# A change to a kernel

A Trainium2 kernel in raw Bass. Each change is traced through the code before it is run; then its result is given, and at the end why.

## The inputs

From the reference program:

~~~python
D_MODEL = 2048
BATCH = 1
SEQ = 512
DEPTH = 2
ROPE_THETA = 10000.0
ROPE_DIM = 64
Q_BLOCK = 128
NORM_EPS = 1e-6
NEG_INF = -1e30
DA_HEADS = 4
DA_QK_DIM = 64
DA_V_DIM = 128
DA_WIDTH = DA_HEADS * DA_V_DIM
DA_SUBLN_EPS = 1e-5
SW_HEADS = 16
SW_KV_HEADS = 2
SW_HEAD_DIM = 64
SW_WINDOW = 128
SW_WIDTH = SW_HEADS * SW_HEAD_DIM
SW_KV_WIDTH = SW_KV_HEADS * SW_HEAD_DIM
MLA_HEADS = 4
MLA_NOPE_DIM = 128
MLA_ROPE_DIM = 64
MLA_V_DIM = 128
MLA_Q_RANK = 512
MLA_KV_RANK = 512
MLA_WIDTH = MLA_HEADS * MLA_V_DIM
D_MIX = DA_WIDTH + SW_WIDTH + MLA_WIDTH
IN_SPLITS = (
    2 * DA_HEADS * DA_QK_DIM, 2 * DA_HEADS * DA_QK_DIM, DA_WIDTH, DA_WIDTH,
    SW_WIDTH, SW_KV_WIDTH, SW_KV_WIDTH, SW_WIDTH,
    MLA_Q_RANK, MLA_KV_RANK, MLA_ROPE_DIM, MLA_WIDTH,
)
D_IN = 5952
DEPTH_2 = 1
D_MIX_2 = D_MODEL
POOL_WIDTH = D_MIX_2 // 2
SSM_WIDTH = D_MIX_2 - POOL_WIDTH
POOL_WINDOWS = (2, 4, 8, 16)
N_POOL_GROUPS = len(POOL_WINDOWS)
POOL_GROUP = POOL_WIDTH // N_POOL_GROUPS
def setup_inputs(seed=0):
    out = dict(first_inputs(seed))
    for name, value in second_inputs(seed + 1).items():
        if name != "x":
            out[name + "_2"] = value
    return out
def setup_inputs(seed=0):
    import zlib
    import numpy as np
    out = dict(_drawn_inputs(seed))
    spreads = {}
    factors = {'diff_subln_w': 2.817,
     'sink_logits': 4.522,
     'mla_q_norm_w': 8.0,
     'mla_kv_norm_w': 8.0,
     'norm_gain_2': 8.0,
     'pool_scale_2': 23.295,
     'a_re_2': 64.0,
     'a_im_2': 62.968,
     'log_dt_2': 64.0,
     'b_re_2': 64.0,
     'b_im_2': 64.0,
     'c_re_2': 64.0,
     'c_im_2': 64.0,
     'final_gain_2': 7.711,
     'p_2': 8.0,
     'w_ple_2': 8.0,
     'w_ple_gate_2': 8.0}
    for name, (base, spread) in spreads.items():
        noise = np.random.default_rng([zlib.crc32(name.encode()), seed]).standard_normal(out[name].shape)
        drawn = base * np.exp(spread * noise) if base else spread * noise
        out[name] = __import__('jax').numpy.asarray(drawn.astype(out[name].dtype))
    for name, factor in factors.items():
        out[name] = (out[name] * factor).astype(out[name].dtype)
    return out
~~~

## The kernel

This version passes the check below. Parts that the changes do not touch are left out, as marked.

~~~python
from contextlib import ExitStack
import numpy as np
import concourse.bass as bass
from concourse import mybir
F32 = mybir.dt.float32
F32R = mybir.dt.float32r
BF16 = mybir.dt.bfloat16
I32 = mybir.dt.int32
ALU = mybir.AluOpType
ACT = mybir.ActivationFunctionType
AX = mybir.AxisListType.X
P = 128
T = 512
TT = T // P
D = 2048
KT = D // P
LAYERS = 2
# ... lines 18 to 118 left out
        self.eng, self.sem, self.n, self.i, self.per = eng, sem, 0, None, 0
    def link(self, ins):
        ins.then_inc(self.sem, 1)
        self.n += 1
        self.eng.wait_ge(self.sem, self.n if self.i is None else self.i * self.per + self.n)
# ... lines 124 to 134 left out
def build_program(nc, x, positions, w_in, w_uq, w_ukv, w_out, p_2, w_in_2, w_pool_2, w_glu_2, w_out_2, w_ple_2,
                  w_ple_gate_2, params, ssm_params, consts, out):
    at, UNITS, ROUNDS = plan_units()
    with ExitStack() as ctx:
        def sb(name, shape, dt=F32):
            return ctx.enter_context(nc.sbuf_tensor(name, shape, dt))
        def sem(name):
            return ctx.enter_context(nc.semaphore(name))
        act_hi = sb("act_hi", [P, KT, T], F32R)
        act_lo = sb("act_lo", [P, KT, T], F32R)
        with nc.sbuf_tensor("tiles_r", [P, KT, T], F32R) as tiles_r:
# ... lines 146 to 150 left out
        with nc.sbuf_tensor("gates_b", [P, 8, T], F32) as gates_b:
# ... lines 152 to 154 left out
        with nc.sbuf_tensor("att_r", [P, 9216], F32R) as att_r:
            pass
        att = sb("att", [P, 9216])
# ... lines 158 to 161 left out
        ones = sb("ones", [P, P])
# ... lines 163 to 169 left out
        pos_i, angle, turns = att[:, 8192:8704].bitcast(I32), att[:, 8192:8704], att[:, 8704:9216]
        prob = [att[:, 0:1024], att[:, 1024:2048], att[:, 8192:9216]]
        prob_t = att[:, 2048:4096].rearrange("p (b n) -> p b n", b=2)
        k_dup = att[:, 4096:5120].rearrange("p (g n) -> p g n", g=2)
        v_b = att[:, 5120:5632].rearrange("p (t n) -> p t n", t=4)
        k_b = att[:, 5632:6144]
        gate = att[:, 6144:7168].rearrange("p (f n) -> p f n", f=2)
        tanh_g = att[:, 7168:8192].rearrange("p (f n) -> p f n", f=2)
        sq = att[:, 8192:9216].rearrange("p (f n) -> p f n", f=2)
        rstd_lat = sq[:, 1]
        rot = [att[:, T * b:T * b + T] for b in range(4)]
        wide = att[:, 0:8192].rearrange("p (k n) -> p k n", k=KT)
# ... lines 182 to 192 left out
        b_st = att[:, 0:2048].rearrange("p (k r n) -> p k r n", k=8, r=2)
        c_st = att[:, 2048:4096].rearrange("p (k r n) -> p k r n", k=8, r=2)
        cs_sn = [(att[:, 4096:4608], att[:, 4608:5120]), (cos_t[:], sin_t[:])]
        s_buf = [(att[:, 5120:5632], att[:, 5632:6144]), (att[:, 7168:7680], att[:, 7680:8192])]
        z_re, z_im = att[:, 6144:6656], att[:, 6656:7168]
        chunk_no = cst[:, 452:452 + CHUNKS]
        gate_raw = att[:, 8192:9216].rearrange("p (f n) -> p f n", f=2)
        gate2, tanh2 = att[:, 8192:8704], att[:, 8704:9216]
        p_feat = att[:, 8192:9216].rearrange("p (k n) -> p k n", k=2)
        ab_st = tiles_flat[:, 0:2048].rearrange("p (k r n) -> p k r n", k=8, r=2)
        ca_st = tiles_flat[:, 2048:4096].rearrange("p (k r n) -> p k r n", k=8, r=2)
        cb_st = cst[:, 128:384].rearrange("p (k n) -> p k n", k=8)
        gates_p = att[:, 4096:8192].rearrange("p (k n) -> p k n", k=8)
        tanh_s = [cos_t, sin_t]
        gates_s = att[:, 0:4096].rearrange("p (k n) -> p k n", k=8)
        wide_flat = att[:, 0:8192]
        scol = sb("scol", [P, 7, 32])
        def qk_high(k):
            return sub_hi[:, k] if k < 4 else sub_lo[:, k - 4]
        def wide_slot(w, slot):
            return w[:, slot].rearrange("p k n -> p (k n)").rearrange("p (k n) -> p k n", k=2)
# ... lines 214 to 219 stand in the diff
        def other_rows(h):
            return own_rows(h + 1)
        SSM_AT = 4096
        b_raw = att[:, SSM_AT:SSM_AT + 1024].rearrange("p (r k c) -> p r k c", r=2, k=32)
        c_raw = att[:, SSM_AT + 1024:SSM_AT + 3072].rearrange("p (r k d n) -> p r k d n", r=2, k=8, d=2)
        pole_in = sin_t[:, 0:POLE_COLS].rearrange("p (r k) -> p r k", r=3)
        pole_tmp = cos_t[:, 0:160].rearrange("p (r k) -> p r k", r=5)
        bd = tiles_flat[:, 0:2048].rearrange("p (r k n) -> p r k n", r=2, k=8)
        lre, ang, sn, tmp, den = (pole_tmp[:, k] for k in range(5))
        half_sin, f_hi, f_lo, q_re, q_im, n_re, n_im = (scol[:, k] for k in range(7))
        are, aim, mag = pole_in[:, 0], pole_in[:, 1], lre
        STEPS = 16
        def units_by(m):
            return 4 + 2 * (m + 1)
        gemm_ps = ctx.enter_context(nc.psum_tensor("gemm_ps", [P, 2, T], F32))
        s_ps = ctx.enter_context(nc.psum_tensor("s_ps", [P, 2, T], F32))
        to_ps = ctx.enter_context(nc.psum_tensor("to_ps", [P, 4, T], F32))
        t_ps, o_ps = to_ps[:, 0:2], to_ps[:, 2:4]
        a_scores = [s_ps[:, :, :], to_ps[:, 1:3]]
# ... lines 239 to 254 left out
        eps_set, last_sq = sem("eps_set"), sem("last_sq")
        busy_set, busy_done = sem("busy_set"), sem("busy_done")
        inv_ready, spread_done = sem("inv_ready"), sem("spread_done")
        rcol_tp, rcol_done = sem("rcol_tp"), sem("rcol_done")
        lat_in, lat_hi, lat_ready = sem("lat_in"), sem("lat_hi"), sem("lat_ready")
        rope_mm, roped = sem("rope_mm"), sem("roped")
        c_rope_hi, c_rope_ready = sem("c_rope_hi"), sem("c_rope_ready")
        c_nope_hi, c_nope_ready = sem("c_nope_hi"), sem("c_nope_ready")
        rot_in = [sem(f"rot_in{b}") for b in range(4)]
        gate_tanh, gate_done, gate_out = sem("gate_tanh"), sem("gate_done"), sem("gate_out")
        gates_in, x_back, x_out = sem("gates_in"), sem("x_back"), [sem(f"x_out{c}") for c in range(3)]
        xnew = sem("xnew")
        scores, shifted, maxed, exped, normed = (sem(k) for k in ("scores", "shifted", "maxed", "exped", "normed"))
        p_tp, p_copied, pv_done, o_taken = (sem(k) for k in ("p_tp", "p_copied", "pv_done", "o_taken"))
        kv_dup = sem("kv_dup")
        kv_taken, v_tp, v_in = sem("kv_taken"), sem("v_tp"), sem("v_in")
        ple_taken = sem("ple_taken")
# ... lines 272 to 277 stand in the diff
        ahead_mm, ahead_taken, ahead_out, ahead_back = (sem(k) for k in (
            "ahead_mm", "ahead_taken", "ahead_out", "ahead_back"))
        poles_in, ssm_in, ssm_tp, ssm_tpc = sem("poles_in"), sem("ssm_in"), sem("ssm_tp"), sem("ssm_tpc")
        ssm_exp, ssm_e0 = sem("ssm_exp"), sem("ssm_e0")
        turns_done, ang_done, trig_done, bu_done = (sem(k) for k in (
            "turns_done", "ang_done", "trig_done", "bu_done"))
        state_done, ssm_y = sem("state_done"), sem("ssm_y")
        gelu_y, gelu_sq, gelu_in, gelu_tanh, gelu_done = (sem(k) for k in (
            "gelu_y", "gelu_sq", "gelu_in", "gelu_tanh", "gelu_done"))
        g_ready, gates_back, gates_scaled = sem("g_ready"), sem("gates_back"), sem("gates_scaled")
        pool_ready, pool_hi, pool_split = sem("pool_ready"), sem("pool_hi"), sem("pool_split")
        pool_in = sem("pool_in")
        p_in, pt_hi, pt_ready = sem("p_in"), sem("pt_hi"), sem("pt_ready")
        wp_taken, pleg_tanh = sem("wp_taken"), sem("pleg_tanh")
        fin_gained, pool_scaled = sem("fin_gained"), sem("pool_scaled")
        fin_in, fin_scaled, fin_out = sem("fin_in"), sem("fin_scaled"), sem("fin_out")
        NORMS = {}
# ... lines 295 to 337 left out
        def _(sp):
# ... lines 339 to 365 left out
            for l in range(LAYERS):
# ... lines 367 to 371 left out
                for j in range(4):
                    slot_free(u0 + j)
                    for half in range(2):
                        load(None, j, w_raw[:, j, :, half * 64:half * 64 + 64],
# ... lines 376 to 445 left out
            def glu_load(r):
                for j in range(2):
                    u = u0 + glu_unit(r, j)
                    slot_free(u)
                    for half in range(2):
                        c = r * 128 + 1024 - half * 1024
                        load(None, u % RING, w_raw[:, u % RING, :, half * 128:half * 128 + 128],
# ... lines 453 to 482 left out
            for l in range(LAYERS):
                for c in range(2):
                    for f in range(2):
                        sp.dma_start(wide[:, 8 + 4 * l + 2 * c + f].rearrange("p (k n) -> p k n", k=2),
# ... lines 487 to 500 left out
        def _(pool):
            pool.nop().then_inc(wlo_done, RING)
            with pool.Fori(0, UNITS // RING) as i:
                for s in range(RING):
                    for half in range(2):
                        k = slice(2 * half, 2 * half + 2)
                        pool.wait_ge(whi_done, i * (2 * RING) + (2 * s + half + 1))
                        ins = pool.tensor_tensor(w_lo[:, s, k], w_raw[:, s, k], w_hi[:, s, k].bitcast(F32), ALU.subtract)
# ... lines 509 to 513 left out
        def _(act):
            own = Chain(act, act_own)
            split_to = [0]
            def split_one(u, slot, turn):
                act.wait_ge(raw_in[slot], turn * 32 + 32)
                act.wait_ge(mm_done, u * 2 + 2)
                for k in range(0, UK, 2):
                    act.copy(w_hi[:, slot, k:k + 2], w_raw[:, slot, k:k + 2]).then_inc(whi_done, 1)
# ... lines 522 to 562 left out
            def exp_step(l, br, m):
# ... lines 564 to 576 left out
                else:
                    nk = (qb + 1) * 128
                    for c in range(2 if br == "A" else 1):
                        src = s_ps[:, n % 2, 0:nk] if br == "C" else a_scores[n % 2][:, c, 0:nk]
# ... lines 581 to 584 left out
            def pt_step(l, br, m):
# ... lines 586 to 590 left out
                if br == "B":
                    v = t_ps[:, :, :].rearrange("p a (s k q) -> p (a s) k q", s=2, k=2)
                    o = prob_t[:, b, :].rearrange("p (a k q) -> p a k q", a=4, k=2)
                    if qb:
                        act.copy(prob_t[:, b, :], t_ps[:, :, :].rearrange("p a n -> p (a n)")).then_inc(p_copied, 1)
                    else:
                        act.copy(o[:, :, 1], v[:, :, 1]).then_inc(p_copied, 1)
                else:
                    nk = (qb + 1) * 128
                    act.copy(prob_t[:, b, 0:nk], t_ps[:, 0, 0:nk]).then_inc(p_copied, 1)
# ... lines 601 to 608 left out
            def nope_split(l, h):
                act.wait_ge(mm_done, unit_end(("ukv", l), 4))
                act.wait_ge(c_rope_ready, 5 * l + 1)
                act.copy(sub_hi[:, h], tiles[:, 12 + h]).then_inc(c_nope_hi, 1)
                act.copy(sub_lo[:, h], tiles[:, h]).then_inc(c_nope_hi, 1)
            def qk_split(l, i):
# ... lines 615 to 617 left out
                act.copy(qk_high(ROPE_A[i]), tiles[:, ROPE_A[i]]).then_inc(qk_hi, 1)
# ... lines 619 to 648 left out
            def raw_out(key, first, pairs_out):
                for r in range(pairs_out):
                    for f in range(2):
                        act.wait_ge(mm_done, unit_end(key, 6 + r) + f + 1)
                        act.copy(tiles[:, first + 2 * r + f], (gemm_ps, s_ps)[r][:, f, :]).then_inc(bank_taken[f], 1)
# ... lines 654 to 660 left out
            def split_x0(c):
# ... lines 662 to 664 left out
                for kt in range(4 * c, 4 * c + 4):
                    act.activation(act_hi[:, kt], tiles[:, kt], ACT.Copy, scale=C("pre", kt)).then_inc(hi_done, 1)
                    act.activation(wide[:, kt], tiles[:, kt], ACT.Square).then_inc(sq_done, 1)
# ... lines 668 to 686 left out
            for l in range(LAYERS):
                through(("ckv", l), 4)
                root(f"cq{l}")
                for kt in range(4):
# ... lines 691 to 693 left out
                    act.copy(sub_hi[:, kt], tiles[:, 4 + kt]).then_inc(lat_hi, 1)
# ... lines 695 to 703 left out
                for kt in range(4):
                    act.wait_ge(lat_in, 8 * l + 4 + kt + 1)
                    act.wait_ge(mm_done, unit_end(("uq", l), 4))
                    act.copy(sub_hi[:, kt], tiles[:, kt]).then_inc(lat_hi, 1)
# ... lines 708 to 714 left out
                for h in range(2):
                    act.copy(q_stack[own_rows(h), h], tiles[own_rows(h), 9]).then_inc(c_rope_hi, 1)
                through(("ukv", l), 2)
                act.wait_ge(roped, l * ROPE_N + ROPES["C"] + 3)
                act.copy(tiles_r[:, KR_HI], tiles[:, 8]).then_inc(c_rope_hi, 1)
                for h in range(2, 4):
                    act.copy(q_stack[own_rows(h), h], tiles[own_rows(h), 10]).then_inc(c_rope_hi, 1)
                through(("ukv", l), 4)
                attention(l, "C", ("bg0", l), g + 2)
                through(("av", l), 2)
                for i in range(4):
                    qk_split(l, i)
                through(("av", l), 6)
                for i in range(4, 7):
                    qk_split(l, i)
                through(("av", l), 8)
                attention(l, "A", ("cg", l), g + 4)
# ... lines 732 to 737 stand in the diff
                through(("bq", l), 12)
                attention(l, "B", ("ag", l), g + 6)
                act.wait_ge(pv_done, ATT_ITEMS * (l + 1))
                act.wait_ge(gate_done, 2 * (g + 8))
                act.wait_ge(normed, ATT_ITEMS * (l + 1))
                act.wait_ge(p_copied, ATT_ITEMS * (l + 1))
                act.wait_ge(y_ready, Y_GATED * (l + 1))
                if l:
                    for s in x_out:
                        act.wait_ge(s, 16 * l)
                act.dma_start(wide, x_dram[:, :, :] if l else x).then_inc(x_back, 16)
                act.dma_start(gates_b[:, 4:6, :], p_2[:, :, :]).then_inc(ahead_in, 16)
                act.dma_start(gates_b[:, 6:8, :], w_ple_2[0].rearrange("(k p) f -> p k f", p=P)
                              [:, :, 1024 + 512 * l:1536 + 512 * l]).then_inc(ahead_in, 16)
                if l == LAYERS - 1:
                    act.wait_ge(roped, LAYERS * ROPE_N)
# ... lines 754 to 764 left out
                for i in range(4):
                    act.copy(sub_hi[:, i], gates_b[:, 4 + i]).then_inc(ahead_hi, 1)
# ... lines 767 to 774 left out
                def ahead_take(c):
                    act.wait_ge(ahead_mm, 4 * l + 2 * c + 2)
                    for f in range(2):
                        act.copy(gates_b[:, 2 + 4 * f:4 + 4 * f, 256 * c:256 * c + 256],
                                 (s_ps, t_ps)[c][:, f, :].rearrange("p (k n) -> p k n", k=2)).then_inc(ahead_taken, 1)
                ahead_take(0)
                through(("wo", l), 32)
                for kt in range(KT):
# ... lines 783 to 792 left out
                    act.activation(wide[:, kt], tiles[:, kt], ACT.Square).then_inc(sq_done, 1)
                    if kt % 4 == 3 and kt > 4:
                        split_until(at[("cq", 1) if l == 0 else ("si", 0)][0] + {7: 6, 11: 8, 15: 12}[kt])
                    if kt in (7, 11, 15):
                        part = slice(0 if kt == 7 else kt - 3, kt + 1)
                        act.dma_start(x_dram[:, part, :], tiles[:, part, :]).then_inc(x_out[kt // 4 - 1], 16)
                if l == LAYERS - 1:
                    act.wait_ge(sq_sum, 6 * l + 6)
                    act.dma_start(att[:, SSM_AT:SSM_AT + SSM_COLS],
# ... lines 802 to 833 left out
            def gates_out(r):
# ... lines 835 to 837 left out
                for f in range(2):
                    act.wait_ge(mm_done, unit_end(("sg", 0), 4 * r + 3) + f + 1)
                    act.copy(gate_raw[:, f], gemm_ps[:, f, :]).then_inc(bank_taken[f], 1)
# ... lines 841 to 874 left out
            act.dma_start(att[:, 0:8192].rearrange("p (k n) -> p k n", k=KT), gate_dram[:, :, :]).then_inc(gates_back, 16)
# ... lines 876 to 882 left out
            def pool_split_hi(r):
                for k in range(2):
# ... lines 885 to 887 left out
                    act.copy(sub_hi[:, 2 * (r % 2) + k], tiles[:, 2 * GROUPS[r] + k]).then_inc(pool_hi, 1)
# ... lines 889 to 941 left out
            act.dma_start(wide, x_dram[:, :, :]).then_inc(x_back, 16)
# ... lines 943 to 945 left out
            for k in range(2):
                act.copy(sub_hi[:, k], p_feat[:, k]).then_inc(pt_hi, 1)
            through(("wo2", 0), 34)
            act.wait_ge(mm_done, unit_end(("wo2", 0), 34))
            for kt in range(KT):
                act.wait_ge(bank_taken[kt % 2], at[("wo2", 0)][1] + kt // 2 + 2)
                act.copy(act_hi[:, kt], tiles[:, kt]).then_inc(hi_done, 1)
# ... lines 953 to 983 left out
            act.copy(sin_t[:], s_ps[:, 0, :]).then_inc(fin_gained, 1)
# ... lines 985 to 987 left out
        def _(dve):
# ... lines 989 to 997 left out
            def lo_part(version, kt, scale, place=None):
                slot = kt if place is None else place
                dve.wait_ge(hi_done, VERS[version] + slot + 1)
                if scale is None:
                    ins = tt(act_lo[:, slot], tiles[:, kt], act_hi[:, slot].bitcast(F32), ALU.subtract)
                else:
                    ins = stt(act_lo[:, slot], tiles[:, kt], scale, act_hi[:, slot].bitcast(F32), ALU.mult, ALU.subtract)
# ... lines 1005 to 1033 left out
            def latent(l, which, first, gain):
                n0 = 8 * l + 4 * which
                for kt in range(5):
# ... lines 1037 to 1039 left out
                    if kt:
                        dve.wait_ge(lat_hi, n0 + kt)
                        tt(sub_lo[:, kt - 1], tiles[:, first + kt - 1], sub_hi[:, kt - 1].bitcast(F32),
                           ALU.subtract).then_inc(lat_ready, 1)
# ... lines 1044 to 1062 left out
            def rope(l, br, views, first=0):
                for k, t in enumerate(views, first):
# ... lines 1065 to 1070 left out
                    own.mark(tt(t_ps[:, n % 2, :], t_ps[:, n % 2, :] if swapped else rot[n % 4], sin_t[:], ALU.mult))
                    own.link(tt(t, t, cos_t[:], ALU.mult))
                    tt(t, t, t_ps[:, n % 2, :], ALU.add).then_inc(roped, 1)
            def max_step(l, br, m):
# ... lines 1075 to 1080 left out
                if br == "B":
                    w0 = 0 if qb else 128
                    dve.wait_ge(p_tp, n - 2)
                    for j in range(4):
                        last = dve.tensor_tensor_reduce(prob[n % 3][:, 256 * j + w0:256 * j + 256],
                                                        s_ps[:, j // 2, j % 2 * 256 + w0:j % 2 * 256 + 256],
# ... lines 1087 to 1094 left out
                else:
                    nk, nc_ = (qb + 1) * 128, 2 if br == "A" else 1
                    src = s_ps[:, n % 2:n % 2 + 1, 0:nk] if br == "C" else a_scores[n % 2][:, :, 0:nk]
                    own.link(dve.reduce_max(sm[:, 0:nc_], src, AX))
                    ts(sm[:, 4:4 + nc_], sm[:, 0:nc_], -SCALE[br], None, ALU.mult).then_inc(maxed, 1)
            def norm_step(l, br, m):
# ... lines 1101 to 1112 left out
                elif br == "A":
                    own.link(dve.reciprocal(sm[:, 20:22], sm[:, 8:10]))
                    own.link(ts(p1, p1, sm[:, 21:22], C("lam", l), ALU.mult, ALU.mult))
                    stt(p0, p0, sm[:, 20:21], p1, ALU.mult, ALU.subtract).then_inc(normed, 1)
# ... lines 1117 to 1131 left out
            def nope_low(l, h):
                for kt, high, n in ((12 + h, sub_hi, 2 * h - 1), (h, sub_lo, 2 * h)):
                    dve.wait_ge(c_nope_hi, 6 * l + n)
                    tt(tiles_r[:, kt], tiles[:, kt], high[:, h].bitcast(F32), ALU.subtract).then_inc(c_nope_ready, 1)
            def qk_low(l, i):
                k = ROPE_A[i]
                dve.wait_ge(qk_hi, 8 * l + i + 1)
                tt(tiles_r[:, k], tiles[:, k], qk_high(k).bitcast(F32), ALU.subtract).then_inc(qk_ready, 1)
# ... lines 1140 to 1171 left out
            dve.memset(ones[:], 1.0)
# ... lines 1173 to 1208 left out
            def lambdas():
                dve.wait_ge(lam_exp, 1)
                own.link(tt(C("lam", 0, 2), C("elam", 0, 2), C("elam", 2, 2), ALU.subtract))
                for l in range(LAYERS):
                    own.link(ts(C("lam", l), C("lam", l), LAM_INIT[l], None, ALU.add))
            def pole_angles():
# ... lines 1215 to 1226 left out
                own.link(tt(f_lo, tmp, f_hi, ALU.subtract))
# ... lines 1228 to 1232 left out
            def pole_inputs():
# ... lines 1234 to 1246 left out
                own.link(tt(q_im, q_im, tmp, ALU.subtract))
                own.link(ts(n_re, n_re, 1.0, None, ALU.add))
                own.link(tt(q_im, q_im, den, ALU.mult))
            for l in range(LAYERS):
# ... lines 1251 to 1260 left out
                take(1, tiles[:, 8], ps=t_ps)
                for r in range(2):
# ... lines 1263 to 1265 left out
                    if r == 0:
# ... lines 1267 to 1269 left out
                        dve.tensor_copy(C("rcol", 0, 4), t_ps[:, 0, :].rearrange("p (t n) -> p t n", t=4)[:, :, 0])\
# ... lines 1271 to 1297 left out
                tt(tiles_r[:, KR_LO], tiles[:, 8], tiles_r[:, KR_HI].bitcast(F32), ALU.subtract).then_inc(c_rope_ready, 1)
                for h in range(4):
                    if h == 2:
                        dve.wait_ge(c_rope_hi, 5 * l + 5)
                    tt(q_stack[other_rows(h), h], tiles[own_rows(h), 9 + h // 2], q_stack[own_rows(h), h].bitcast(F32),
                       ALU.subtract).then_inc(c_rope_ready, 1)
                for b, ps in enumerate((s_ps, o_ps)):
# ... lines 1305 to 1314 left out
                def av_take(b):
                    round_done(("av", l), 7, b)
                    for t in range(2):
                        ins = ts(tiles[:, 8 + 2 * b + t], (s_ps, o_ps)[b][:, t, :], C("rcol", 2 * b + t), None, ALU.mult)
                    ins.then_inc(bank_taken[b], 1)
                rope(l, "A", [tiles[:, k] for k in ROPE_A[0:5]])
                for i in range(4):
                    qk_low(l, i)
                rope(l, "A", [tiles[:, k] for k in ROPE_A[5:7]], 5)
                for i in range(4, 7):
                    qk_low(l, i)
                av_take(0)
                rope(l, "A", [tiles[:, ROPE_A[7]]], 7)
                av_take(1)
                attention(l, "A", ("cg", l), g + 4)
                dve.wait_ge(o_taken, 12 * l + 8)
                y4 = tiles[:, 0:4]
# ... lines 1332 to 1337 stand in the diff
                             1.0 / 128, SUB_EPS, ALU.mult, ALU.add)
                ins.then_inc(sub_var, 1)
                for f in range(2):
                    round_done(("bq0", l), 3, f)
                    take(f, tiles[:, 4 + f])
                dve.wait_ge(sub_sqrt, l + 1)
                own.link(dve.reciprocal(att[:, 2048:4096], att[:, 2048:4096]))
                own.link(stt(y4, y4, C("sub", l), att[:, 2048:4096].rearrange("p (k n) -> p k n", k=4),
                             ALU.mult, ALU.mult))
                for f, dst in enumerate((k_b, v_feat)):
                    round_done(("bkv", l), 3, f)
                    tt(dst, o_ps[:, f, :], rstd[:], ALU.mult).then_inc(kv_taken, 1)
                def bq_take(r):
                    for f in range(2):
                        round_done(("bq", l), 4 * r + 3, f)
                        take(f, tiles[:, 6 + 2 * r + f])
                bq_take(0)
# ... lines 1355 to 1360 left out
                for gg in range(2):
                    for half in range(2):
                        ins = dve.tensor_copy(k_dup[64 * half:64 * half + 64, gg], k_b[64 * gg:64 * gg + 64])
# ... lines 1364 to 1372 left out
                for first, count in ((0, 2), (2, 2), (4, 3)):
# ... lines 1374 to 1383 left out
                    if first == 2:
                        for i in range(4):
                            dve.wait_ge(ahead_hi, 4 * l + i + 1)
                            tt(sub_lo[:, i], gates_b[:, 4 + i], sub_hi[:, i].bitcast(F32),
                               ALU.subtract).then_inc(ahead_ready, 1)
# ... lines 1389 to 1399 left out
                for kt in range(KT + 2):
                    if kt < KT:
                        if kt >= 14:
                            dve.wait_ge(bank_taken[kt % 2], at[("wo", l)][1] + 9)
                        if kt:
                            dve.wait_ge(xnew, KT * l + kt)
                        own.link(tt(o_ps[:, 1, :], tiles[:, kt], o_ps[:, 0, :], ALU.mult))
                        stt(tiles[:, kt], o_ps[:, 1, :], C("post", 16 * l + kt), wide[:, kt],
                            ALU.mult, ALU.add).then_inc(xnew, 1)
                    if 1 <= kt <= KT:
                        dve.wait_ge(xnew, KT * l + kt)
                        lo_part(f"x{l + 1}", kt - 1, pre[kt - 1])
                    if 10 <= kt < 16:
                        dve.wait_ge(sq_done, KT * (l + 1) + kt - 1)
                        if kt > 10:
                            dve.wait_ge(sq_sum, 6 * l + kt - 10)
                        tt(wide[:, 7], wide[:, 7], wide[:, kt - 2], ALU.add).then_inc(sq_sum, 1)
                dve.wait_ge(sq_sum, 6 * (l + 1))
                own.link(tt(wide_flat[:, 0:4 * T], wide_flat[:, 0:4 * T], wide_flat[:, 4 * T:8 * T], ALU.add))
                own.link(tt(wide_flat[:, 0:2 * T], wide_flat[:, 0:2 * T], wide_flat[:, 2 * T:4 * T], ALU.add))
# ... lines 1420 to 1425 stand in the diff
                for f in range(2):
                    round_done(("si", 0), 6 + r if r < 2 else 4 * r + 3, f)
                    take(f, tiles[:, 8 + 2 * r + f], ps=(gemm_ps, s_ps, t_ps, gemm_ps)[r])
            for s in x_out[:2]:
                dve.wait_ge(s, 16 * LAYERS)
            take_inputs(0)
            take_inputs(1)
            dve.wait_ge(ssm_in, 16)
            bb = tiles_flat[:, 2048:3072].rearrange("p (r k c) -> p r k c", r=2, k=32)
            bt = tiles_flat[:, 3072:3584].rearrange("p (k c) -> p k c", k=32)
            bd_g = tiles_flat[:, 0:2048].rearrange("p (r k g c) -> p r k g c", r=2, k=32, g=2)
            qc = [scol[:, 3 + r, :].unsqueeze(2).broadcast_to([P, 32, 16]) for r in range(2)]
            own.link(tt(bb[:, 0], b_raw[:, 0], qc[0], ALU.mult))
            own.link(tt(bt, b_raw[:, 1], qc[1], ALU.mult))
            own.link(tt(bb[:, 0], bb[:, 0], bt, ALU.subtract))
            own.link(tt(bb[:, 1], b_raw[:, 1], qc[0], ALU.mult))
            own.link(tt(bt, b_raw[:, 0], qc[1], ALU.mult))
# ... lines 1443 to 1447 left out
            ab = att[:, 8192:9216].rearrange("p (r k c) -> p r k c", r=2, k=32)
# ... lines 1449 to 1451 left out
            own.link(tt(ab[:, 0], ab[:, 0], bt, ALU.subtract))
# ... lines 1453 to 1458 left out
            for i, ps in enumerate((s_ps, t_ps)):
# ... lines 1460 to 1466 left out
            ct = att[:, 4096:5120].rearrange("p (k q c) -> p k q c", k=8, q=4)
# ... lines 1468 to 1476 left out
            own.link(tt(ca4[1], ca4[1], ct, ALU.subtract))
            take_inputs(3)
            dve.wait_ge(ssm_tpc, 2)
            for i, ps in enumerate((s_ps, t_ps)):
                ins = dve.tensor_copy(att[:, 1024 * i:1024 * i + 1024], ps[:, :, :].rearrange("p a n -> p (a n)"))
# ... lines 1482 to 1489 left out
            for i, ps in enumerate((s_ps, t_ps)):
                ins = dve.tensor_copy(tiles_flat[:, 1024 * i:1024 * i + 1024], ps[:, :, :].rearrange("p a n -> p (a n)"))
            ins.then_inc(ssm_tp, 1)
            one = ones[:, 0:1].broadcast_to([P, CHUNKS])
            own.link(dve.tensor_tensor_scan(chunk_no, one, one, -1.0, ALU.mult, ALU.add))
            dve.nop().then_inc(ssm_tp, 1)
            HALVES = [slice(h * CHUNKS, (h + 1) * CHUNKS) for h in range(2)]
            def angles(n):
                c, s = cs_sn[n % 2]
                dve.wait_ge(turns_done, n + 1)
                for k in (1, 2):
                    for h, v in enumerate(HALVES):
                        mark = own.mark(stt(s[:, v], chunk_no, scol[:, k, 2 * n + h:2 * n + h + 1], s[:, v], ALU.mult,
                                            ALU.subtract if k == 1 else ALU.add))
# ... lines 1504 to 1506 left out
                tt(s, s, c, ALU.subtract).then_inc(ang_done, 1)
            def state_step(n):
                c, s = cs_sn[n % 2]
                u_re, u_im = ((s_ps, t_ps)[n % 2][:, :, r * CHUNKS:(r + 1) * CHUNKS] for r in range(2))
# ... lines 1511 to 1521 left out
                m_dif = own.mark(tt(u_re, zi, u_re, ALU.subtract))
# ... lines 1523 to 1549 left out
                own.link(tt(sr, sr, u_re, ALU.subtract))
# ... lines 1551 to 1562 left out
            def wp_out(r):
                g = GROUPS[r]
                dve.wait_ge(g_ready, 8)
                for f in range(2):
                    round_done(("glu", 0), wp_unit(r), f)
                    stt(tiles[:, 2 * g + f], (s_ps, t_ps, o_ps, s_ps)[r][:, f, :], C("pscale", 2 * g + f),
                        gates_p[:, 2 * g + f], ALU.mult, ALU.mult).then_inc(wp_taken, 1)
            def pool_tile(k, nth):
# ... lines 1571 to 1577 left out
                stt(v, src, 1.0 / w, v, ALU.mult, ALU.subtract).then_inc(pool_ready, 1)
# ... lines 1579 to 1586 left out
            def pool_split_lo(r):
                for k in range(2):
                    dve.wait_ge(pool_hi, 2 * r + k + 1)
                    tt(sub_lo[:, 2 * (r % 2) + k], tiles[:, 2 * GROUPS[r] + k], sub_hi[:, 2 * (r % 2) + k].bitcast(F32),
                       ALU.subtract).then_inc(pool_split, 1)
# ... lines 1592 to 1597 left out
            def pool_round(r):
                for f in range(2):
# ... lines 1600 to 1603 left out
                    else:
                        tt(t, (s_ps, t_ps, o_ps)[r - 1][:, f, :], rstd[:], ALU.mult).then_inc(pool_in, 1)
# ... lines 1606 to 1642 left out
            for k in range(8):
                dve.wait_ge(hi_done, VERS["g"] + k + 1)
                stt(act_lo[:, k], tiles[:, 8 + k], 0.5, act_hi[:, k].bitcast(F32), ALU.mult,
                    ALU.subtract).then_inc(act_ready, 1)
# ... lines 1647 to 1654 left out
            def lo_y2(kt):
                slot = (kt + 8) % 16
                dve.wait_ge(hi_done, VERS["y2"] + kt + 1)
                stt(act_lo[:, slot], tiles[:, kt], 0.5 if kt < 8 else 0.25, act_hi[:, slot].bitcast(F32),
                    ALU.mult, ALU.subtract).then_inc(act_ready, 1)
# ... lines 1660 to 1687 left out
            def add_residual(i):
                for f in range(2):
                    round_done(("wo2", 0), wo2_unit(i, 3), f)
                    k = 2 * i + f
                    tt(tiles[:, k], gemm_ps[:, f, :], wide[:, k], ALU.add).then_inc(bank_taken[f], 1)
            def ple_take(r):
# ... lines 1694 to 1696 left out
                dve.tensor_copy(wide[:, 2 * r:2 * r + 2], (s_ps, o_ps)[r % 2][:, :, :]).then_inc(ple_taken, 1)
            add_residual(0)
            for k in range(2):
                dve.wait_ge(pt_hi, k + 1)
                tt(sub_lo[:, k], p_feat[:, k], sub_hi[:, k].bitcast(F32), ALU.subtract).then_inc(pt_ready, 1)
# ... lines 1702 to 1714 left out
            with dve.Fori(0, 7) as i:
                own.enter(i, 6)
                for f in range(2):
                    at_k = bass.ds(i * 1024 + f * 512, T)
                    w, t = wide_flat[:, at_k], tiles_flat[:, at_k]
# ... lines 1720 to 1727 left out
            for f in range(2):
                w, t = wide[:, 14 + f], tiles[:, 14 + f]
# ... lines 1730 to 1737 left out
        def _(pe):
# ... lines 1739 to 1772 left out
            def tokens_unit(u, slot, op, k0, first, last):
                pe.wait_ge(wlo_done, u + (RING + 1))
                hi, lo = wide_slot(w_hi, slot), wide_slot(w_lo, slot)
                for t in range(TT):
                    for k in range(2):
                        a_hi, a_lo = (v[:, k0 + k, t * 128:(t + 1) * 128] for v in op)
                        mm = product((s_ps, o_ps)[t // 2][:, t % 2, :], a_hi, a_lo, hi[:, k], lo[:, k],
# ... lines 1780 to 1794 left out
            def ones_product(norm, squares=(sq[:, 0],), lasts=None):
                pe.wait_ge(ssq_in, SSQ[norm])
                for i, s in enumerate(squares):
                    if i and lasts is not None:
                        pe.wait_ge(last_sq, lasts + i)
                    mm = pe.matmul(o_ps[:, 0, :], ones[:], s, start=i == 0, stop=i == len(squares) - 1)
                mm.then_inc(ssq_out, 1)
            def token_sums(square, first, last):
                for t in range(TT):
                    mm = pe.matmul(o_ps[:, 1, t:t + 1], square[:, t * P:(t + 1) * P], ones[:, 0:1], start=first and t == 0,
# ... lines 1805 to 1814 left out
            def spread(count, ps=o_ps):
                pe.wait_ge(inv_ready, count)
                pe.matmul(ps[:, 0, :], ones[:], rstd[:], start=True, stop=True).then_inc(spread_done, 1)
            def ple_ahead(l, c, f):
                cut = slice(256 * c + 128 * f, 256 * c + 128 * f + 128)
                pe.wait_ge(ahead_ready, 4 * l + 4)
                for k in range(2):
                    mm = product((s_ps, t_ps)[c][:, f, :], sub_hi[:, 2 + k, cut], sub_lo[:, 2 + k, cut], sub_hi[:, k],
                                 sub_lo[:, k], k == 0, k == 1)
                mm.then_inc(ahead_mm, 1)
            def first_pairs(key, version, layers_done):
                u0, r0 = at[key]
                groups = [(p, f, slice(128 * f, 128 * f + 128)) for p in range(2) for f in range(2)]
                def part(j, k, ps_groups):
                    first, last, kt = j == 0 and k == 0, j == 3 and k == 3, 4 * j + k
                    pe.wait_ge(hi_done, VERS[version] + kt + 1)
                    for p, f, w in ps_groups:
                        ps, slot = (gemm_ps, s_ps)[p][:, f, :], (2 * j + p) % RING
# ... lines 1833 to 1839 left out
                    for p, f, w in ps_groups:
                        ps, slot = (gemm_ps, s_ps)[p][:, f, :], (2 * j + p) % RING
# ... lines 1842 to 1845 left out
                for j in range(4):
# ... lines 1847 to 1849 left out
                    if j == 0 and not layers_done:
                        for p in range(2):
                            for k in range(UK):
                                part(j, k, groups[2 * p:2 * p + 2])
                    else:
                        for k in range(UK):
                            part(j, k, groups)
            def rope(l, br, views, first=0):
                for k, (t, sems) in enumerate(views, first):
# ... lines 1859 to 1862 left out
                    pe.matmul(t_ps[:, n % 2, :], perm, t, start=True, stop=True).then_inc(rope_mm, 1)
            def score_step(l, br, m):
                n, h, qb = item(l, br, m)
                q = slice(qb * 128, qb * 128 + 128)
# ... lines 1867 to 1880 left out
                if br == "B":
# ... lines 1882 to 1885 left out
                    for a in range(2):
                        for s in range(2):
                            mm = pe.matmul(s_ps[:, a, s * 256 + w0:(s + 1) * 256],
# ... lines 1889 to 1893 left out
                if br == "A":
# ... lines 1895 to 1898 left out
                    for i, (left, right) in enumerate(((q_hi, k_hi), (q_hi, k_lo), (q_lo, k_hi))):
                        for c in range(2):
                            rows = slice(64 * c, 64 * c + 64)
                            pe.matmul(a_scores[n % 2][:, c, 0:nk], left[rows, q], right[rows, 0:nk],
                                      start=i == 0, stop=i == 2, skip_group_check=True)
                else:
                    c = n % 2
                    if h:
                        if qb == 0:
                            pe.wait_ge(c_nope_ready, 6 * l + 2 * h)
                        product(s_ps[:, c, 0:nk], sub_hi[:, h, q], tiles_r[:, 12 + h, q], sub_lo[:, h, 0:nk],
                                tiles_r[:, h, 0:nk], True, False)
                    else:
                        pe.matmul(s_ps[:, c, 0:nk], tiles[:, 12 + h, q], tiles[:, h, 0:nk], start=True, stop=False,
# ... lines 1913 to 1915 left out
                    pe.matmul(s_ps[:, c, 0:nk], q_stack[:, h, q], tiles_r[:, KR_HI, 0:nk], start=False, stop=False,
                              skip_group_check=True)
                    pe.matmul(s_ps[:, c, 0:nk], q_stack[:, h, q], tiles_r[:, KR_LO, 0:nk], start=False, stop=True,
                              skip_group_check=True)
                for c in range(2) if br == "A" else (n % 2,):
                    mm = pe.matmul((a_scores[n % 2] if br == "A" else s_ps)[:, c, q], ident_b[:], mask_b[:],
                                   start=False, stop=True, skip_group_check=True)
                mm.then_inc(scores, 1)
            def tp_step(l, br, m):
# ... lines 1925 to 1933 left out
                for a, k in blocks:
                    mm = pe.transpose(t_ps[:, a, k * 128:(k + 1) * 128],
                                      prob[n % 3][:, a * 512 + k * 128:a * 512 + (k + 1) * 128], ident)
                mm.then_inc(p_tp, 1)
            def pv_step(l, br, m):
                n, h, qb = item(l, br, m)
                b = n % 2
                q = slice(qb * 128, qb * 128 + 128)
# ... lines 1942 to 1980 left out
            pe.wait_ge(busy_set, 1)
            for _ in range(36):
                mm = pe.matmul(s_ps[:, 0, :], mask_b[:], mask_b[:].unsqueeze(1).broadcast_to([P, 4, P]),
                               start=True, stop=True)
            mm.then_inc(busy_done, 1)
            for l in range(LAYERS):
                first_pairs(("cq", l), f"x{l}", l)
                if l == 0:
                    pe.wait_ge(cst_in, 16)
                    pe.wait_ge(ready, 1)
                u0 = at[("ckr", l)][0]
                if l:
                    pe.wait_ge(ahead_taken, 4 * l)
                for j in range(4):
                    pe.wait_ge(wlo_done, u0 + j + (RING + 1))
                    for k in range(UK):
                        mm = product(t_ps[:, 1, :], w_hi[:, j, k, 0:128], w_lo[:, j, k, 0:128], act_hi[:, 4 * j + k],
# ... lines 1998 to 2004 stand in the diff
                    if j == 2:
                        ones_product(f"cq{l}")
                one_pair(("ckv", l), 1, 0)
                pe.wait_ge(rstd_done, NORMS[f"x{l}"] + 1)
                for t in range(TT):
                    mm = pe.transpose(t_ps[:, 0, t * 128:(t + 1) * 128], rstd[:, t * 128:(t + 1) * 128], ident)
                mm.then_inc(rcol_tp, 1)
                for j in range(1, 4):
                    one_pair(("ckv", l), 1, j)
                u0, r0 = at[("uq", l)]
                if l == 0:
                    pe.wait_ge(lam_sum, 1)
                    pe.matmul(o_ps[:, 1, 0:4], ones[0:64, :], C("prod", 0, 4)[0:64], start=True, stop=True)\
                        .then_inc(lam_mm, 1)
                pe.wait_ge(lat_ready, 8 * l + 4)
                for j in range(2):
                    unit(u0 + j, j, [r0 + j] * 2, PAIR, sub_op, 0, 4, True, True)
# ... lines 2022 to 2028 left out
                for j in range(8):
                    one_pair(("bg1", l), j // 4, j % 4)
                    if j == 1:
                        ones_product(f"ckv{l}")
# ... lines 2033 to 2038 left out
                pe.wait_ge(lat_ready, 8 * l + 8)
                for j in range(2):
                    unit(u0 + j, j, [r0 + j] * 2, PAIR, sub_op, 0, 4, True, True)
                if l:
                    pe.wait_ge(o_taken, 12 * l)
                for n in range(2):
                    tokens_unit(u0 + 2 + n, 2 + n, sub_op, 2 * n, n == 0, n == 1)
                pe.wait_ge(bank_taken[0], r0 + 4)
                pe.wait_ge(roped, l * ROPE_N + 3)
                attention(l, "C", ("bg0", l))
                pairs(("aqk", l), 4)
                pe.wait_ge(p_copied, l * ATT_ITEMS + 16)
                pe.wait_ge(o_taken, 12 * l + 4)
                for n in range(8):
                    tokens_unit(at[("av", l)][0] + n, n % 4, wide_op, 2 * n, n == 0, n == 7)
                pe.wait_ge(bank_taken[0], at[("av", l)][1] + 2)
                attention(l, "A", ("cg", l))
# ... lines 2056 to 2066 stand in the diff
                    unit(at[("bkv", l)][0] + j, j, None, PAIR, wide_op, j * UK, UK, j == 0, j == 3, o_ps)
                r1 = at[("bq", l)][1]
                for j in range(4):
                    one_pair(("bq", l), 0, j)
                pe.wait_ge(sub_var, l + 1)
                for j in range(4):
                    one_pair(("bq", l), 1, j)
                    if j == 1:
                        pe.wait_ge(kv_taken, 2 * l + 2)
                        for t in range(TT):
                            mm = pe.transpose(o_ps[:, 0, t * 128:(t + 1) * 128], v_feat[:, t * 128:(t + 1) * 128], ident)
                        mm.then_inc(v_tp, 1)
                for j in range(4):
                    one_pair(("bq", l), 2, j)
                rope(l, "B", [(tiles[:, 10 + j], [(bank_taken[j], r1 + 4)]) for j in range(2)], 7)
                pe.wait_ge(kv_dup, l + 1)
                attention(l, "B", ("ag", l))
                one_pair(("wo", l), 0, 1, tiles_of=f"y{l}", banks=[None, PAIR[1]])
                for j in range(2, 4):
                    one_pair(("wo", l), 0, j, tiles_of=f"y{l}")
                pairs(("wo", l), 7, first=1)
                for j in range(4):
                    one_pair(("wo", l), 7, j)
                    if j == 2:
                        first_square(f"post{l}", sq[:, 0])
                last_square(last_sqs[0], 2 * l + 1, False)
                last_square(last_sqs[1], 2 * l + 2, True)
                ple_ahead(l, 0, 0)
                spread(l + 1)
                ple_ahead(l, 0, 1)
                ple_ahead(l, 1, 0)
                ple_ahead(l, 1, 1)
# ... lines 2099 to 2105 stand in the diff
                for k in range(8):
                    for r in range(2):
                        ps = (s_ps if k < 4 else t_ps)[:, k % 4 // 2, (k % 2) * 256 + r * 128:(k % 2) * 256 + r * 128 + 128]
                        mm = pe.transpose(ps, c_raw[:, r, k].rearrange("p d n -> p (d n)") if v == 1 else bd[:, r, k], ident)
                mm.then_inc(ssm_tpc, 1)
            def last_inputs(j):
                u0, r0 = at[("si", 0)]
                unit(u0 + 12 + j, j, [r0 + 1, r0 + 1], PAIR, wide_op, j * UK, UK, j == 0, j == 3)
            last_inputs(0)
            last_inputs(1)
            pe.wait_ge(ssm_in, 16)
            for f in range(2):
                pe.wait_ge(bank_taken[f], at[("si", 0)][1] + 4)
            state_rows(1)
            last_inputs(2)
            last_inputs(3)
            pe.wait_ge(ssm_tp, 2)
# ... lines 2123 to 2134 left out
            def inputs_step(m):
# ... lines 2136 to 2143 left out
                chs = [slice(32 * q, 32 * q + 32) for q in (2 * (m % 2), 2 * (m % 2) + 1)]
                for r in range(2):
                    ps = [(s_ps, t_ps)[m % 2][:, h, r * CHUNKS:(r + 1) * CHUNKS] for h in range(2)]
# ... lines 2147 to 2152 left out
            def outputs_pair(k):
# ... lines 2154 to 2158 left out
                for q in range(4):
                    ch, (re, im) = slice(32 * q, 32 * q + 32), s_buf[q // 2]
                    y = o_ps[ch, k % 2, :].rearrange("p (j e) -> p e j", e=2)
                    h = slice(q % 2 * CHUNKS, (q % 2 + 1) * CHUNKS)
# ... lines 2163 to 2184 left out
            one_pair(("pi", 0), 1, 0, ps=s_ps)
            one_pair(("pi", 0), 1, 1, ps=s_ps)
            outputs_pair(STEPS // 2 - 1)
            one_pair(("pi", 0), 1, 2, ps=s_ps)
            one_pair(("pi", 0), 1, 3, ps=s_ps)
            pe.wait_ge(state_done, STEPS)
            for j in range(4):
                one_pair(("pi", 0), 2, j, ps=t_ps)
# ... lines 2193 to 2195 left out
            def wp_product(r):
# ... lines 2197 to 2202 left out
                unit(u, u % RING, None, PAIR, sub_op, 2 * (r % 2), 2, True, True, (s_ps, t_ps, o_ps, s_ps)[r])
# ... lines 2204 to 2224 left out
            def ple_product(r):
# ... lines 2226 to 2228 left out
                unit(u, u % RING, None, PAIR, sub_op, 0, 2, True, True, (s_ps, o_ps)[r % 2])
# ... lines 2230 to 2250 left out
            spread(LAYERS + 1, s_ps)
# ... lines 2252 to 2277 left out
~~~

## The check

Each version is built for the chip and then run in the instruction-level simulator with its race detector on. The run must end, and the outputs must be finite and agree with the reference within bounds. A version can fail by a data race, a semaphore race, a deadlock, NaN or inf, wrong values, a read of memory that it has not written, or a refusal by the build. The simulator fills memory that was never written with NaN and refuses most reads of bytes that still belong to an earlier tile.

## Change 1, to the kernel above

~~~diff
--- before.py
+++ after.py
@@ -214,6 +214,7 @@
         v_feat = att[:, 3072:3584]
         q_stack = att_r[:, 4096:6144].rearrange("p (h n) -> p h n", h=4)
         KR_HI, KR_LO = 11, 8
+        ones_r = att_r[:, 4096:4224]
         def own_rows(h):
             return slice(64 * (h % 2), 64 * (h % 2) + 64)
         NOPE_AT = {1: 1, 4: 2, 7: 3}
@@ -272,6 +273,7 @@
         trig_in, trig_out = sem("trig_in"), sem("trig_out")
         lam_sum, lam_mm, lam_exp = sem("lam_sum"), sem("lam_mm"), sem("lam_exp")
         sub_sq, sub_mm, sub_var, sub_sqrt = sem("sub_sq"), sem("sub_mm"), sem("sub_var"), sem("sub_sqrt")
+        sub_sq_hi, sub_sq_split = sem("sub_sq_hi"), sem("sub_sq_split")
         y_ready, sq_sum = sem("y_ready"), sem("sq_sum")
         qk_hi, qk_ready = sem("qk_hi"), sem("qk_ready")
         ahead_in, ahead_hi, ahead_ready = sem("ahead_in"), sem("ahead_hi"), sem("ahead_ready")
@@ -732,6 +734,10 @@
                 act.wait_ge(gate_out, 16 * SPILLED * (l + 1))
                 act.wait_ge(scores, l * ATT_ITEMS + FIRST["A"] + 16)
                 act.dma_start(gates_b[:, :, :], gate_dram[:, 4:12, :]).then_inc(gates_in, 16)
+                act.wait_ge(sub_sq, l + 1)
+                for i in range(2):
+                    act.copy(att_r[:, 2048 + 1024 * i:3072 + 1024 * i], att[:, 1024 * i:1024 * i + 1024])\
+                        .then_inc(sub_sq_hi, 1)
                 through(("bq0", l), 4)
                 act.wait_ge(sub_var, l + 1)
                 act.activation(att[:, 2048:4096], att[:, 2048:4096], ACT.Sqrt).then_inc(sub_sqrt, 1)
@@ -1332,6 +1338,12 @@
                 dve.wait_ge(p_tp, l * ATT_ITEMS + 32)
                 dve.wait_ge(pv_done, l * ATT_ITEMS + 32)
                 tt(att[:, 0:2048].rearrange("p (k n) -> p k n", k=4), y4, y4, ALU.mult).then_inc(sub_sq, 1)
+                dve.tensor_copy(ones_r, ones[:])
+                for i in range(2):
+                    half = slice(1024 * i, 1024 * i + 1024)
+                    dve.wait_ge(sub_sq_hi, 2 * l + i + 1)
+                    tt(att_r[:, half], att[:, half], att_r[:, 2048 + 1024 * i:3072 + 1024 * i].bitcast(F32), ALU.subtract)\
+                        .then_inc(sub_sq_split, 1)
                 dve.wait_ge(sub_mm, l + 1)
                 for i, ps in enumerate((s_ps, t_ps)):
                     ins = ts(att[:, 2048 + 1024 * i:3072 + 1024 * i], ps[:, :, :].rearrange("p a n -> p (a n)"),
@@ -1420,6 +1432,7 @@
                 own.mark(tt(wide[:, 0], wide[:, 0], wide[:, 1], ALU.add))
                 dve.wait_ge(sq_done, KT * (l + 2))
                 own.link(tt(wide[:, 14], wide[:, 14], wide[:, 15], ALU.add))
+                own.link(tt(wide[:, 0], wide[:, 0], wide[:, 14], ALU.add))
                 dve.nop().then_inc(ssq_in, 1)
             rms(f"x{LAYERS}")
             def take_inputs(r):
@@ -1998,7 +2011,7 @@
                                      act_lo[:, 4 * j + k], j == 0 and k == 0, j == 3 and k == 3)
                     mm.then_inc(mm_done, 2)
                     if j == 1:
-                        ones_product(f"x{l}", [wide[:, 0], wide[:, 14]] if l else [wide[:, 0]])
+                        ones_product(f"x{l}", [wide[:, 0]])
                 u0, first_free = at[("ckv", l)][0], at[("cq", l)][1] + 1
                 for j in range(4):
                     unit(u0 + j, j, [first_free, first_free], PAIR, wide_op, j * UK, UK, j == 0, j == 3)
@@ -2056,11 +2069,13 @@
                 for j in range(4):
                     one_pair(("bq0", l), 0, j)
                     if j == 2:
-                        pe.wait_ge(sub_sq, l + 1)
+                        pe.wait_ge(sub_sq_split, 2 * l + 2)
                         pe.wait_ge(p_copied, l * ATT_ITEMS + 32)
                         for k in range(4):
-                            mm = pe.matmul((s_ps if k < 2 else t_ps)[:, k % 2, :], ones[:],
-                                           att[:, 512 * k:512 * k + 512], start=True, stop=True)
+                            for part in range(2):
+                                at_k = 2048 * (1 - part) + 512 * k
+                                mm = pe.matmul((s_ps if k < 2 else t_ps)[:, k % 2, :], ones_r,
+                                               att_r[:, at_k:at_k + 512], start=part == 0, stop=part == 1)
                         mm.then_inc(sub_mm, 1)
                 pe.wait_ge(o_taken, 12 * l + 8)
                 for j in range(4):
@@ -2099,7 +2114,7 @@
             first_pairs(("si", 0), f"x{LAYERS}", LAYERS)
             pe.wait_ge(ahead_taken, 4 * LAYERS)
             one_pair(("si", 0), 2, 0, ps=t_ps)
-            ones_product(f"x{LAYERS}", [wide[:, 0], wide[:, 14]])
+            ones_product(f"x{LAYERS}", [wide[:, 0]])
             for j in range(1, 4):
                 one_pair(("si", 0), 2, j, ps=t_ps)
             def state_rows(v):
~~~

### Trace

1. The diff, hunk by hunk.
- H1: new view `ones_r = att_r[:, 4096:4224]`, F32R, [128, 128].
- H2: new semaphores `sub_sq_hi`, `sub_sq_split`.
- H3 (ScalarE): waits `sub_sq >= l+1`, then two copies att[0:2048] → att_r[2048:4096], each incrementing `sub_sq_hi`.
- H4 (VectorE): `tensor_copy(ones_r, ones[:])`, then two subtracts into att_r[0:1024] and att_r[1024:2048], each incrementing `sub_sq_split`.
- H5 (VectorE): adds wide[:, 14] into wide[:, 0] before the `ssq_in` nop.
- H6, H8 (TensorE): `ones_product` reads only wide[:, 0].
- H7 (TensorE): the wait moves from `sub_sq` to `sub_sq_split >= 2l+2`; each of four banks (s_ps 0/1, t_ps 0/1) gets two F32R matmuls.

2. Aliasing. `att_r` is allocated and released at once, and `att` of the same shape follows directly. This reads as the same bytes under two names, so att_r[c] is att[c]. The layout agrees: `q_stack` at 4096:6144 lies over `k_dup`, `v_b` and `k_b`. All new indices lie below 9216.

3. Semaphore counts. For l=0, ScalarE raises `sub_sq_hi` to 1 and 2, and VectorE waits 2·0+i+1 = 1, 2. For l=1 the values are 3 and 4 on both sides. `sub_sq_split` reaches 2, then 4, and TensorE waits 2l+2 = 2, 4. Each semaphore has a single incrementing engine whose queue is FIFO, so each wait has one meaning.

4. Can ScalarE's new copies overwrite live bytes at att[2048:4096]? That range is `prob_t`, read by `pv_step` and written by ScalarE's own `pt_step` copies. VectorE waits `p_tp` and `pv_done >= l*ATT_ITEMS+32` before the square that increments `sub_sq`, and ScalarE waits `sub_sq`. The transposed probabilities were consumed by those matmuls, so the earlier writes and reads are complete. The read of att[0:2048] follows the same wait.

5. The subtracts. For i=0, the output is att_r[0:1024] and the inputs are att[0:1024] and att_r[2048:3072] bitcast. It waits `sub_sq_hi >= 2l+1`, which follows ScalarE's read of att[0:1024] and its write of the high part. For i=1, the range is [1024:2048] against [3072:4096], behind count 2l+2. ScalarE's second copy reads [1024:2048] and writes [3072:4096], disjoint from the first subtract. The square's write is ordered before both through `sub_sq` → ScalarE → `sub_sq_hi`. The output overlaps in0 exactly, element for element, and all inputs start at partition 0.

6. Later users of those bytes. VectorE's `ts` into att[2048:4096] waits `sub_mm >= l+1`, attached to the last matmul. The Trainium skill, "PSUM — Partial Sum Buffer", states that matmuls start and complete in program order, so all eight reads are finished. ScalarE's Sqrt waits `sub_var`. `v_feat` [3072:3584] is written later as before. In layer 1, attention's writes of att[0:2048] under the `att` name come long after `sub_mm`.

7. Deadlock? The new ScalarE wait on `sub_sq` stands before `through(("bq0", l), 4)`, which splits the weights. VectorE's path to `sub_sq` needs `o_taken >= 12l+8`, `p_tp` and `pv_done` at +32. All come from attention A, which precedes bq0 in TensorE's program, and ScalarE's attention A part precedes the new wait. Nothing leading to `sub_sq` depends on TensorE's `one_pair(("bq0", l), 0, j)` in the printed lines. Next, TensorE at j=2 waits `sub_sq_split`, which needs VectorE's two subtracts and, through `sub_sq_hi`, ScalarE's two copies, issued before `through`. The body of VectorE's `attention(l, "A", ("cg", l), g+4)` is left out; the cg units are issued within TensorE's attention A, so ScalarE has split them by then. No cycle shows.

8. `ones_r`: who wrote it, and what was there? att[4096:4224] belongs to `q_stack` (attention C, read by score matmuls before A) and to `k_dup` (attention B of the previous layer). Both sets of TensorE reads precede the pv matmuls counted in `pv_done >= l*ATT_ITEMS+32`, which VectorE waited for. ScalarE's `q_stack` copy is ordered through `c_rope_hi` waits on VectorE. `ones` was set by VectorE's memset at the start. The copy F32 → F32R writes under the name that TensorE reads, so the first read finds written bytes.

9. Is the `ones_r` write ordered before TensorE's read? The copy carries no increment. TensorE waits `sub_sq_split >= 2l+2`, attached to the second subtract, two VectorE instructions later. The Trainium skill, "TensorE: Matmul & The Clock Gate", gives the VectorE queue as strict FIFO, and the increment sits on an engine instruction rather than a nop. The printed code has the same form in `av_take` and `ins.then_inc(sub_var, 1)`, where only the last instruction signals. That supports the order but does not prove how the detector treats a sequencer wait between the instructions.

10. Is the later overwrite of `ones_r` safe? The `k_dup` copies write att[4096:5120] after VectorE's `wait_ge(sub_mm, l+1)`, so the matmul reads are complete. Against VectorE's own copy into `ones_r`, the chain runs copy → `sub_sq_split` → matmuls → `sub_mm`.

11. Matmul indices. For k=0, part 0 reads 2048:2560 (high) and part 1 reads 0:512 (low). For k=3, the ranges are 3584:4096 and 1536:2048. The high part of column c lies at 2048+c, so the pairs match. Each group has start then stop on its own bank [128, 512] fp32 = 2 KiB, and it finishes before the next opens. Both operands are F32R and written under `att_r`. The sum is hi + lo, the square to near fp32 precision. Bank waits (`p_copied`, plus VectorE's order) are kept.

12. H5. The add reads wide[:, 0], written by the `own.mark` add, and wide[:, 14], written by the `own.link` add. The link waits for `own.n`; VectorE is the only incrementer, so that count also covers the marked add before it. The body of `mark` is left out. The new link waits its own completion before the nop, so `ssq_in` fires after the sum lands. The extra increment raises `n` consistently, since `link` counts as it goes and this code lies outside the `Fori`.

13. H6 and H8. For l=0, x0 read only wide[:, 0] before and still does. For x1 and x2, wide[:, 0] now holds both parts, so the total is unchanged. With one square the matmul has start and stop true. The removed read of wide[:, 14] carried no wait, as `lasts` is None. `ssq_out` still follows the last reader of wide.

14. Weighing. No count disagrees, no cycle appears in the printed lines, and the values equal the old sums up to rounding. The riskiest new access is TensorE's read of `ones_r`, closed by `pe.wait_ge(sub_sq_split, 2 * l + 2)` through VectorE's FIFO order. The remaining risk is a race report on that unsignalled copy, or a complaint about the in-place subtract across the two names. The forecast is a pass.

Verdict before the run: it passes the check (chance of passing: 80 in 100).

### Result

The version passed the check. It also gave the right result on a Trainium2 chip.

## Why change 1 passed

A near version read memory that it had not written, or went out of bounds:

~~~text
RuntimeError: Attempt to read data for sbuf tensor att (id: 17) accessed memory that's potentially conflicting with
  - att_r (line 155, 
~~~

From that version to this one:

~~~diff
--- before.py
+++ after.py
@@ -1343,5 +1343,5 @@
                     half = slice(1024 * i, 1024 * i + 1024)
                     dve.wait_ge(sub_sq_hi, 2 * l + i + 1)
-                    tt(att_r[:, half], att[:, half], att[:, 2048 + 1024 * i:3072 + 1024 * i], ALU.subtract)\
+                    tt(att_r[:, half], att[:, half], att_r[:, 2048 + 1024 * i:3072 + 1024 * i].bitcast(F32), ALU.subtract)\
                         .then_inc(sub_sq_split, 1)
                 dve.wait_ge(sub_mm, l + 1)
~~~

`att` and `att_r` are two names over the same bytes, and the simulator ties bytes to the name that last wrote them. ScalarE's new `act.copy(att_r[:, 2048 + 1024 * i:3072 + 1024 * i], ...)` writes the high halves under `att_r`. The subtract must therefore read them under that name, and `att_r[:, 2048 + 1024 * i:3072 + 1024 * i].bitcast(F32)` does so.

The near version read columns 2048:3072 and 3072:4096 through `att`. The message reports a read of `att` "potentially conflicting with" `att_r`. It names no columns, but this operand is all that differs from the version that passed, so this read is the one refused. The rule comes from the message. The wait `sub_sq_hi >= 2 * l + i + 1` is the same in both versions, so ordering was not the fault. On a chip the address is the same under either name, so the near version would likely compute the same values (not run).

The other reads also match their writers: `att[:, half]` was written under `att` by the square, and the matmuls read `ones_r` and both halves under `att_r`. The `ts` into `att[:, 2048 + 1024 * i:...]` rewrites those bytes under `att`, after `sub_mm`, before the Sqrt reads them.

The trace in hindsight. Steps 2, 5, 8 and 11 decided it: they established the aliasing and checked the writer's name for `ones_r` and the matmul operands. Step 5 quoted the `att_r` bitcast operand but checked only its order, not that the name itself keeps the read legal, which is the line the near version lacked. Step 2 inferred the aliasing from the allocation order; the message supports it. Steps 7, 8 and 12 rested on left-out bodies (`attention`, `mark`). The pass settles both open doubts for the checker: the unsignalled `tensor_copy(ones_r, ones[:])` raised no race, and the in-place subtract across the two names was accepted.

To carry over. When a change writes through one of two tensor names that share bytes, such as `att_r` and `att`, check for each later read that it uses the name of the last writer, with a `bitcast` where the dtype differs. A correct semaphore wait does not satisfy this check of the simulator.
